# A change to a kernel

A Trainium2 kernel in raw Bass. Each change is traced through the code before it is run; then its result is given, and at the end why.

## The inputs

From the reference program:

~~~python
D_MODEL = 1024
BATCH = 1
SEQ = 512
DEPTH = 1
SSD_EXPAND = 2
D_INNER = SSD_EXPAND * D_MODEL
SSD_HEAD_DIM = 64
SSD_HEADS = D_INNER // SSD_HEAD_DIM
SSD_GROUPS = 8
SSD_STATE = 128
SSD_CONV = 5
SSD_CHUNK = 128
CONV_DIM = D_INNER + 2 * SSD_GROUPS * SSD_STATE
ATTN_HEAD_DIM = 64
ATTN_Q_HEADS = D_MODEL // ATTN_HEAD_DIM
ATTN_KV_HEADS = 4
ATTN_WIDTH = ATTN_Q_HEADS * ATTN_HEAD_DIM
KV_WIDTH = ATTN_KV_HEADS * ATTN_HEAD_DIM
WINDOW = 128
BLOCK = 128
N_BUCKETS = 32
MAX_DISTANCE = 128
D_FF = 4 * D_MODEL
EPS = 1e-6
IN_SPLITS = (D_INNER, CONV_DIM, 2 * SSD_HEADS, ATTN_WIDTH, KV_WIDTH, KV_WIDTH, 2 * D_MODEL)
N_IN = sum(IN_SPLITS)
DEPTH_2 = 2
N_A_LAYERS = DEPTH_2 // 2
N_B_LAYERS = DEPTH_2 - N_A_LAYERS
CHUNK = 128
A_WIDTH = 2 * D_MODEL
A_GROUPS = 8
A_GROUP_CH = A_WIDTH // A_GROUPS
HEAD_DIM = 64
N_Q_HEADS = D_MODEL // HEAD_DIM
N_KV_HEADS = 4
Q_PER_KV = N_Q_HEADS // N_KV_HEADS
B_WIDTH = N_Q_HEADS * HEAD_DIM
KV_WIDTH_2 = N_KV_HEADS * HEAD_DIM
def setup_inputs(seed=0):
    out = dict(first_inputs(seed))
    for name, value in second_inputs(seed + 1).items():
        if name != "x":
            out[name + "_2"] = value
    return out
def setup_inputs(seed=0):
    import zlib
    import numpy as np
    out = dict(_drawn_inputs(seed))
    spreads = {}
    factors = {'attn_sink': 8.0, 'a_ln_g_2': 3.626, 'a_ln_b_2': 8.0}
    for name, (base, spread) in spreads.items():
        noise = np.random.default_rng([zlib.crc32(name.encode()), seed]).standard_normal(out[name].shape)
        drawn = base * np.exp(spread * noise) if base else spread * noise
        out[name] = __import__('jax').numpy.asarray(drawn.astype(out[name].dtype))
    for name, factor in factors.items():
        out[name] = (out[name] * factor).astype(out[name].dtype)
    return out
~~~

## The kernel

This version passes the check below. Parts that the changes do not touch are left out, as marked.

~~~python
from contextlib import ExitStack
import math
import numpy as np
import concourse.bass as bass
from concourse import mybir
F32 = mybir.dt.float32
FR = mybir.dt.float32r
ALU = mybir.AluOpType
ACT = mybir.ActivationFunctionType
AX = mybir.AxisListType
P = 128
TOK = 512
NT = TOK // P
DM = 1024
KT = DM // P
NCOL = 512
DI = 2048
G = 8
R = 4
HP = 64
GW = R * HP
NH = G * R
NQ = 16
EPS = 1e-6
NEG = -1.0e30
P_X0, P_Z, P_KV, P_SSD, P_QG, P_GA, P_AO, P_WO = 0, 2, 12, 13, 17, 21, 23, 25
P_MLP, P_V, P_UZ, P_A2O, P_KV2, P_QZ, P_BO, NPAN = 27, 43, 47, 55, 59, 60, 64, 66
O_X0, O_Z, O_KV, O_SSD, O_QG, O_GA, O_AO, O_WO = 0, 2, 12, 13, 15, 19, 21, 23
O_MLP, O_V, O_UZ, O_A2O, O_KV2, O_QZ, O_BO = 25, 37, 41, 49, 51, 52, 56
PC = {}
_n = 0
for _name, _w in (("pre_mix", 8), ("pre_mlp", 8), ("a_pre", 8), ("kv_norm", 8), ("b_pre", 8), ("ssd_norm", 16),
                  ("conv_w", 160), ("conv_b", 32), ("d_skip", 32), ("a_log", 64), ("dt_bias", 64),
                  ("sink1", 16), ("sink2", 16), ("b_s", 8)):
    PC[_name] = _n
    _n += _w
NPAR = _n
C_ID, C_U, C_L, C_SLOPE = 0, 128, 256, 384
NCONST = 400
class Chain:
    def __init__(self, eng, sem):
        self.eng, self.sem, self.n, self.i, self.n0, self.per = eng, sem, 0, None, 0, 0
    def __call__(self, ins):
        self.n += 1
        ins.then_inc(self.sem, 1)
        v = self.n if self.i is None else self.i * self.per + self.n
        self.eng.wait_ge(self.sem, v)
    def enter(self, i, per):
        self.i, self.per, self.n0 = i, per, self.n
    def leave(self, times):
        assert self.n - self.n0 == self.per, (self.n - self.n0, self.per)
        self.n, self.i = self.n0 + times * self.per, None
def two_blocks(nc, d, out):
    ctx = ExitStack()
    with ctx:
        map_start = (nc.sbuf_base + 31) // 32 * 32
        def at(name, offset, shape, dt=F32):
            return nc.alloc_sbuf_tensor_at(name, shape, dt, offset=map_start + offset)
        def sem(name):
            return ctx.enter_context(nc.semaphore(name))
        KB = 1024
        A0, B0, W0, RAW0, X0, R0, C0 = 0, 32 * KB, 96 * KB, 128 * KB, 144 * KB, 160 * KB, 198 * KB
        a_hi = at("a_hi", A0, [P, KT, TOK], FR)
        a_lo = at("a_lo", A0 + 16 * KB, [P, KT, TOK], FR)
        w_hi = at("w_hi", W0, [P, KT, NCOL], FR)
        w_lo = at("w_lo", W0 + 16 * KB, [P, KT, NCOL], FR)
        raw = at("raw", RAW0, [P, KT, NCOL])
        x_res = at("x_res", X0, [P, NT, DM])
        const = at("const", C0, [P, NCONST])
        par = at("par", C0 + 1600, [P, NPAR])
        c_at = C0 + 1600 + 4 * NPAR
        c_at = (c_at + 31) // 32 * 32
# ... lines 73 to 83 left out
        def col(name, i, n=1):
            return par[:, PC[name] + i:PC[name] + i + n]
        xn0 = at("xn0", B0, [P, NT, DM])
        junk0 = at("junk0", B0 + 16 * KB, [P, DM])
# ... lines 88 to 107 left out
        sq_t = at("sq_t", B0 + 62 * KB, [P, GW])
        u_raw = at("u_raw", R0 + 16 * KB, [P, 4, TOK])
        u_acc = at("u_acc", R0 + 24 * KB, [P, 4, TOK])
        e_buf = [at("e_buf0", R0 + 32 * KB, [P, TOK]), at("e_buf1", R0 + 34 * KB, [P, TOK])]
        off_t = at("off_t", R0 + 36 * KB, [P, 2, GW])
# ... lines 113 to 144 left out
        mb = [ctx.enter_context(nc.psum_tensor(f"main{m}", [P, 512], F32)) for m in range(4)]
        ab = [ctx.enter_context(nc.psum_tensor(f"aux{m}", [P, 512], F32)) for m in range(4)]
        cs_dram = nc.dram_tensor("cs_rows", (2, G, R, TOK), F32, kind="Internal").ap()
        rel_dram = nc.dram_tensor("rel_rows", (NQ, P * TOK), F32, kind="Internal").ap()
# ... lines 149 to 153 left out
        bank_free = sem("bank_free")
        def one_up(count):
            return count + 1
        def load_quarter(eng, p, q):
            if isinstance(p, int):
                src = d["w_stream"][p, q]
            else:
                src = d["w_stream"][bass.ds(p, 1), q].rearrange("o p n -> p (o n)")
            eng.dma_start(raw[:, 2 * q:2 * q + 2, :].rearrange("p k n -> p (k n)"), src) \
               .then_inc(raw_landed[q], 16)
        def make_hi(eng, p, k, first=False):
            if k % 2 == 0:
                eng.wait_ge(raw_landed[k // 2], (p + 1) * 16)
            if not first:
                eng.wait_ge(step_done, (p - 1) * 8 + k + 1)
            eng.activation(w_hi[:, k, :], raw[:, k, :], ACT.Copy).then_inc(hi_done, 1)
        def make_lo(eng, p, k):
            eng.wait_ge(hi_done, p * 8 + k + 1)
            eng.tensor_tensor(w_lo[:, k, :], raw[:, k, :], w_hi[:, k, :].bitcast(F32),
                              ALU.subtract).then_inc(lo_done, 1)
        def main_step(eng, p, k, act_hi, act_lo, feature_major, og, first=True, last=True, free_wait=True,
                      before=None, after=None):
            eng.wait_ge(lo_done, p * 8 + k + 1)
            for m in range(4):
                if first and k == 0 and free_wait:
                    eng.wait_ge(bank_free, (og - 1) * 4 + m + 1)
                if before is not None:
# ... lines 181 to 195 left out
        def wait_full(eng, p, og, m):
            if m < 3:
                eng.wait_ge(bank_full, og * 3 + m + 1)
            else:
                eng.wait_ge(step_done, p * 8 + 8)
# ... lines 201 to 207 left out
        dve_chain, act_chain = sem("dve_chain"), sem("act_chain")
        class NormOperand:
            def __init__(self, name, src, outs, tiles=KT, src_col=0, banks=(0, 1)):
                self.src, self.outs, self.tiles, self.src_col, self.banks = src, outs, tiles, src_col, banks
                self.turned, self.hi, self.ready = sem(name + "_turned"), sem(name + "_hi"), sem(name + "_ready")
            def pe(self, eng, ks=None):
                for k in ks if ks is not None else range(self.tiles):
                    b = ab[self.banks[k % 2]]
                    if k >= 2:
                        eng.wait_ge(self.ready, (k - 1) * len(self.outs))
                    for m in range(NT):
                        c = self.src_col + k * P
                        t = eng.transpose(b[:, m * P:m * P + P], self.src[:, m, c:c + P], ident)
                    t.then_inc(self.turned, 1)
            def act(self, eng, ks=None):
                for k in ks if ks is not None else range(self.tiles):
                    eng.wait_ge(self.turned, k + 1)
                    for gain, hi, lo in self.outs:
                        eng.activation(hi(k), ab[self.banks[k % 2]][:, :], ACT.Copy, scale=gain(k)).then_inc(self.hi, 1)
            def dve(self, eng, ks=None):
                for k in ks if ks is not None else range(self.tiles):
                    eng.wait_ge(self.hi, (k + 1) * len(self.outs))
                    for gain, hi, lo in self.outs:
                        eng.scalar_tensor_tensor(lo(k), ab[self.banks[k % 2]][:, :], gain(k), hi(k).bitcast(F32),
                                                 ALU.mult, ALU.subtract).then_inc(self.ready, 1)
        def to_a(gain):
            return (gain, lambda k: a_hi[:, k, :], lambda k: a_lo[:, k, :])
        def to_b(gain):
            return (gain, lambda k: b_hi[:, k, :], lambda k: b_lo[:, k, :])
        norm_sq, norm_ms, norm_rs, norm_xn = sem("norm_sq"), sem("norm_ms"), sem("norm_rs"), sem("norm_xn")
        class RowNorm:
            def __init__(self, i, dst, junk_t, s):
                self.i, self.dst, self.junk, self.s = i, dst, junk_t, s
            def act(self, eng, ready):
                for m in range(NT):
                    ready(eng, m)
                    if m:
                        eng.wait_ge(norm_sq, self.i * NT + m)
                    eng.activation(self.junk[:, :], x_res[:, m, :], ACT.Square,
                                   accum_out=small[:, self.s + m:self.s + m + 1]).then_inc(norm_sq, 1)
            def dve_ms(self, eng):
                eng.wait_ge(norm_sq, self.i * NT + NT)
                v = small[:, self.s:self.s + NT]
                eng.tensor_scalar(v, v, 1.0 / DM, EPS, ALU.mult, ALU.add).then_inc(norm_ms, 1)
            def pool(self, eng):
                eng.wait_ge(norm_ms, self.i + 1)
                v = small[:, self.s:self.s + NT]
                eng.tensor_tensor(v, v, minus_half.broadcast_to((P, NT)), ALU.pow).then_inc(norm_rs, 1)
            def dve_scale(self, eng):
                eng.wait_ge(norm_rs, self.i + 1)
                for m in range(NT):
                    eng.tensor_scalar(self.dst[:, m, :], x_res[:, m, :], small[:, self.s + m:self.s + m + 1], None,
                                      ALU.mult).then_inc(norm_xn, 1)
            def pe_wait(self, eng):
                eng.wait_ge(norm_xn, self.i * NT + NT)
        minus_half = small[:, 0:1]
        res_sq, res_ms, res_rs, res_new, res_gain = sem("res_sq"), sem("res_ms"), sem("res_rs"), sem("res_new"), sem("res_gain")
        class Residual:
            def __init__(self, i, pan, og, gain_row, s, out_panels=2):
                self.i, self.p, self.og, self.gain_row, self.s, self.np = i, pan, og, gain_row, s, out_panels
            def load_gain(self, eng):
                eng.dma_start(g_row[:, :], row_bcast(d[self.gain_row], 0, DM)).then_inc(res_gain, 16)
            def dve_take(self, eng, n, add=False, og=None, p=None):
                og = self.og + n if og is None else og
                p = self.p + (n + 1) * self.np - 1 if p is None else p
                for m in range(NT):
                    wait_full(eng, p, og, m)
                    f = fb[:, m, n * NCOL:(n + 1) * NCOL]
                    if add:
                        eng.tensor_tensor(f, f, mb[m][:, :], ALU.add).then_inc(bank_free, 1)
                    else:
                        eng.tensor_copy(f, mb[m][:, :]).then_inc(bank_free, 1)
            def act_sq(self, eng, n, og=None):
                og = self.og + n if og is None else og
                for m in range(NT):
                    i = n * NT + m
                    eng.wait_ge(bank_free, og * 4 + m + 1)
                    if i:
                        eng.wait_ge(res_sq, self.i * 2 * NT + i)
                    eng.activation(junk[:, 0:NCOL], fb[:, m, n * NCOL:(n + 1) * NCOL], ACT.Square,
                                   accum_out=small[:, self.s + i:self.s + i + 1]).then_inc(res_sq, 1)
            def dve_ms(self, eng, ch):
                eng.wait_ge(res_sq, (self.i + 1) * 2 * NT)
                v, w = small[:, self.s:self.s + NT], small[:, self.s + NT:self.s + 2 * NT]
                ch(eng.tensor_tensor(v, v, w, ALU.add))
                eng.tensor_scalar(v, v, 1.0 / DM, EPS, ALU.mult, ALU.add).then_inc(res_ms, 1)
            def pool(self, eng):
                eng.wait_ge(res_ms, self.i + 1)
                v = small[:, self.s:self.s + NT]
                eng.tensor_tensor(v, v, minus_half.broadcast_to((P, NT)), ALU.pow).then_inc(res_rs, 1)
            def dve_add(self, eng, ch):
                eng.wait_ge(res_rs, self.i + 1)
                eng.wait_ge(res_gain, 16 * (self.i + 1))
                for m in range(NT):
                    f = fb[:, m, :]
                    ch(eng.scalar_tensor_tensor(f, f, small[:, self.s + m:self.s + m + 1], g_row[:, :], ALU.mult, ALU.mult))
                    eng.tensor_tensor(x_res[:, m, :], x_res[:, m, :], f, ALU.add).then_inc(res_new, 1)
                eng.wait_ge(res_new, (self.i + 1) * NT)
            def wait_new(self, eng, m):
                eng.wait_ge(res_new, self.i * NT + m + 1)
        def row_bcast(ap, off, n):
            return bass.AP(ap.tensor, off, [[0, P], [1, n]])
        norm0 = RowNorm(0, xn0, junk0, 4)
        op0 = NormOperand("op0", xn0, [to_a(lambda k: col("pre_mix", k))])
        conv_done, silu_done = sem("conv_done"), sem("silu_done")
        turned = sem("turned")
        aux_free = [sem("aux2_free"), sem("aux3_free")]
        decay_landed = [sem(f"decay_landed{h}") for h in range(R)]
        xdt_done, xw_done, skip_done = sem("xdt_done"), sem("xw_done"), sem("skip_done")
        arg_done, decay_done, t_done = sem("arg_done"), sem("decay_done"), sem("t_done")
        states_full = sem("states_full")
        y_full, off_full, gated = sem("y_full"), sem("off_full"), sem("gated")
        y_sq, y_ms, y_rs, y_normed = sem("y_sq"), sem("y_ms"), sem("y_rs"), sem("y_normed")
        off_scaled = sem("off_scaled")
        op_y = NormOperand("op_y", y_all, [(lambda k: col("ssd_norm", k), lambda k: f_hi[:, k, :], lambda k: f_lo[:, k, :])], tiles=16)
        TILES = [2, 3, 0, 1]
        OFF = [(0, 1), (3, 0), (1, 0), (1, 1), (2, 0), (2, 1)]
        def load_decay(eng, g, r):
            if isinstance(g, int):
                src = bass.AP(cs_dram.tensor, (g * R + r) * TOK, [[0, P], [NH * TOK, 2], [1, TOK]])
            else:
                row = cs_dram[:, bass.ds(g, 1), r, :]
                src = bass.AP(row.tensor, row.offset, [[0, P], [NH * TOK, 2], [1, TOK]])
            eng.dma_start(dmat[r][:, :, :], src).then_inc(decay_landed[r], 16)
        def per_head(arr, c0, cn, dr, g):
            v = arr[:, c0:c0 + cn, dr * NH:dr * NH + NH]
            v = v[:, :, bass.ds(g * R, R)]
            return v.unsqueeze(3).broadcast_to((P, cn, R, HP))
        def y_group(g):
            return y_all[:, :, bass.ds(g * GW, GW)]
        def pe_turn(eng, g, part):
            bank = part % 2
            if not (isinstance(g, int) and part < 2):
                eng.wait_ge(aux_free[bank], g * 5 + part // 2)
            eng.wait_ge(silu_done, g * 4 + part + 1)
            b = ab[2 + bank]
            for c in range(NT):
                cs = slice(c * P, c * P + P)
                if part == 1:
                    x = eng.matmul(b[:, cs], u_acc[:, 2, cs], c_st[:, cs], start=True, stop=True)
                else:
                    x = eng.transpose(b[:, cs], u_acc[:, (2, None, 0, 1)[part], cs], ident)
            x.then_inc(turned, 1)
        def pe_states(eng, g, i):
            if i == 0:
                eng.wait_ge(xw_done, g * 2 + 2)
            eng.wait_ge(aux_free[i % 2], g * 5 + (2 + i // 2))
            for dr in range(2):
                c = i if dr == 0 else 3 - i
                x = eng.matmul(ab[2 + i % 2][:, dr * GW:(dr + 1) * GW], b_tok[:, c, :], xw[:, dr, c, :], start=True, stop=True)
            x.then_inc(states_full, 1)
        def pe_y(eng, g, r):
            eng.wait_ge(t_done, g * 4 + r + 1)
            for c in range(NT):
                for dr in range(2):
                    x = eng.matmul(ab[c // 2][:, (c % 2) * GW + r * HP:(c % 2) * GW + r * HP + HP],
                                   dmat[r][:, dr, c * P:c * P + P], xdt[:, dr, c, r * HP:r * HP + HP],
                                   start=(dr == 0), stop=(dr == 1))
            x.then_inc(y_full, 1)
        def pe_off(eng, g, i):
            bank = (i + 1) % 2
            if i == 0:
                eng.wait_ge(aux_free[0], g * 5 + 4)
            eng.wait_ge(aux_free[bank], g * 5 + (3, 4, 4)[i])
            for n in (2 * i, 2 * i + 1):
                c, dr = OFF[n]
                h = c - 1 if dr == 0 else 2 - c
                x = eng.matmul(ab[2 + bank][:, (n % 2) * GW:(n % 2) * GW + GW], c_st[:, c * P:c * P + P], hst[:, h, dr, :],
                               start=True, stop=True)
            x.then_inc(off_full, 1)
        v_turned, v_in, k_cur_in = sem("v_turned"), sem("v_in"), sem("k_cur_in")
        logits, biased, maxed = sem("logits"), sem("biased"), sem("maxed")
        exp_done, sink_exp, den_done = sem("exp_done"), sem("sink_exp"), sem("den_done")
        p_turned, p_in, values, att_out = sem("p_turned"), sem("p_in"), sem("values"), sem("att_out")
        class Attention:
            def __init__(self, i, width, o, sink):
                self.b, self.w, self.o, self.sink = 2 * i, width, o, sink
            def span(self, c):
                lo = max(c - 1, 0)
                hi = min(c + (1 if self.w == 384 else 0), NT - 1)
                return lo, hi - lo + 1, (lo - (c - 1)) * P
            def act_take_kv(self, eng, p, og):
                for m in range(4):
                    wait_full(eng, p, og, m)
                    dst = kt_sb[:, m, :] if m < 2 else vt_sb[:, m - 2, :]
                    eng.activation(dst, mb[m][:, :], ACT.Copy).then_inc(bank_free, 1)
            def pe_turn_v(self, eng, og):
                for j in range(2):
                    eng.wait_ge(bank_free, og * 4 + 3 + j)
                    for c in range(NT):
                        t = eng.transpose(ab[j][:, c * P:c * P + P], vt_sb[:, j, c * P:c * P + P], ident)
                    t.then_inc(v_turned, 1)
            def act_v(self, eng):
                for j in range(2):
                    eng.wait_ge(v_turned, self.b + j + 1)
                    eng.activation(v_sb[:, :, j * P:j * P + P], ab[j][:, :].rearrange("p (c n) -> p c n", c=NT),
                                   ACT.Copy).then_inc(v_in, 1)
            def act_take_q(self, eng, j, p, og):
                eng.wait_ge(logits, one_up(j * 32 + self.b * 32))
                eng.activation(k_cur[:, :], kt_sb[:, bass.ds(j, 1), :].rearrange("p o n -> p (o n)"), ACT.Copy).then_inc(k_cur_in, 1)
                for m in range(4):
                    wait_full(eng, p, og, m)
                    eng.activation(q_sb[:, m, :], mb[m][:, :], ACT.Copy, scale=0.125).then_inc(bank_free, 1)
            def pe_logits(self, eng, j, t, c, og):
                half, r = t // 4, t % 4
                if t == 0 and c == 0:
                    eng.wait_ge(bank_free, og * 4 + 4)
                    eng.wait_ge(k_cur_in, j + (self.b + 1))
# ... lines 416 to 424 left out
            def pe_turn_p(self, eng, j, t, c):
                n = j * 32 + (self.b * 32 + t * 4 + c)
                lo, nb, off = self.span(c)
                eng.wait_ge(exp_done, one_up(n + 1))
                eng.wait_ge(p_in, one_up(n))
                for b in range(nb):
                    x = eng.transpose(ab[2][:, b * P:b * P + P], pr[t % 2][:, c, off + b * P:off + b * P + P], ident)
                x.then_inc(p_turned, 1)
# ... lines 433 to 446 left out
            def dve_logits(self, eng, ch, j, t):
# ... lines 448 to 463 left out
                eng.wait_ge(exp_done, one_up(j * 32 + (self.b * 32 + t * 4)))
                eng.tensor_scalar(ng, mx, sk, -1.0, ALU.max, ALU.mult).then_inc(maxed, 1)
            def sink_col(self, j, t):
                return par[:, bass.ds(j * 8 + PC[self.sink] + t, 1)]
            def act_exp(self, eng, j, t):
# ... lines 469 to 471 left out
                sm = 36 + 4 * (t % 2)
                eng.wait_ge(den_done, one_up(j * 8 + (self.b * 8 + max(t - 1, 0))))
                eng.wait_ge(values, one_up(j * 32 + (self.b * 32 + max(t - 1, 0) * 4)))
                for c in range(NT):
                    eng.activation(pr[t % 2][:, c, 0:self.w], lg[:, c, 0:self.w], ACT.Exp,
# ... lines 477 to 480 left out
            def act_turned(self, eng, j, t):
                for c in range(NT):
                    n = j * 32 + (self.b * 32 + t * 4 + c)
                    lo, nb, off = self.span(c)
                    eng.wait_ge(p_turned, n + 1)
                    if not (t == 0 and c < 2):
                        eng.wait_ge(values, one_up(n - 1))
                    else:
                        eng.wait_ge(values, one_up(j * 32 + self.b * 32))
                    eng.activation(pt[c % 2][:, 0:nb * P], ab[2][:, 0:nb * P], ACT.Copy).then_inc(p_in, 1)
# ... lines 491 to 535 left out
        def ao(k):
            return a_hi[:, k, :], a_lo[:, k, :]
        def bo(k):
            return b_hi[:, k, :], b_lo[:, k, :]
        def y_dst(j, k, in_a, in_b):
            if isinstance(j, int):
                return in_a[:, (j - 2) * 4 + k, :]
            return in_b[:, bass.ds(j * 4 + k, 1), :].rearrange("p o t -> p (o t)")
        def rel_bias(j):
            v = rel_dram[bass.ds(j * 8, 8), :]
            return bass.AP(rel_dram.tensor, v.offset + 127, [[TOK - 1, P], [P * TOK, 8], [1, 384]])
        def gate_bias(j):
            v = d["b_gate"][bass.ds(j * NCOL, NCOL)]
            return bass.AP(v.tensor, v.offset, [[0, P], [1, NCOL]])
# ... lines 550 to 565 left out
        def _(pool):
# ... lines 567 to 575 left out
            with pool.Fori(0, P_Z + 1) as p:
                for k in range(KT):
                    make_lo(pool, p, k)
            def ssd_pool(gp, half):
                g = gp * 2 + half
                for dr in range(2):
# ... lines 582 to 621 left out
        def _(act):
            ch = Chain(act, act_chain)
            def hi(p, ks=range(KT), first=False):
                for k in ks:
                    make_hi(act, p, k, first)
            def load(dst, src, signal):
                act.dma_start(dst, src).then_inc(signal, 16)
            def load_bgate(i):
                load(bgate[:, :], row_bcast(d["b_gate"], i * NCOL, NCOL), bg_landed)
# ... lines 631 to 666 left out
            def take_x(p):
                for m in range(4):
                    wait_full(act, p, p, m)
                    act.activation(u_raw[:, m, :], mb[m][:, :], ACT.Copy).then_inc(bank_free, 1)
            def silu(g, n):
                m = TILES[n]
                act.wait_ge(conv_done, g * 4 + n + 1)
                act.activation(c_st[:, :] if m == 3 else u_acc[:, m, :], u_acc[:, m, :], ACT.Silu).then_inc(silu_done, 1)
            def take_turned(g, part):
                act.wait_ge(turned, g * 4 + part + 1)
                if part == 0:
                    act.activation(b_tok[:, :, :].rearrange("p c n -> p (c n)"), ab[2][:, :], ACT.Copy).then_inc(aux_free[0], 1)
                else:
                    t = part - 2
                    act.wait_ge(skip_done, g)
                    act.activation(x_tok[:, :, t * P:(t + 1) * P], ab[2 + t][:, :].rearrange("p (c n) -> p c n", c=NT), ACT.Copy).then_inc(aux_free[t], 1)
# ... lines 683 to 695 left out
            def ssd_act(gp, half):
                g = gp * 2 + half
                last = isinstance(gp, int) and half == 1
                def slots(a, b):
                    for s in range(a, b):
                        q = half * 12 + s
                        if isinstance(gp, int) and q >= 16:
                            break
                        make_hi(act, gp * 3 + (P_Z + 1 + q // 8), q % 8)
                def decay_exp(r):
                    act.wait_ge(arg_done, g * 4 + r + 1)
                    act.activation(e_buf[r % 2][:, :], e_buf[r % 2][:, :], ACT.Exp).then_inc(decay_done, 1)
                if half == 0:
                    take_x(gp * 3 + 1)
                decay_exp(0)
                decay_exp(1)
                slots(0, 4)
                if half == 1:
                    if last:
                        att1.act_take_kv(act, P_KV, O_KV)
                    else:
                        take_x(gp * 3 + (P_Z + 1))
                decay_exp(2)
                decay_exp(3)
                slots(4, 7)
                if not last:
                    for r in range(R):
                        act.wait_ge(y_full, g * 4 + (r + 1))
                        load_decay(act, g + 1, r)
                slots(7, 8)
                if half == 0:
                    for m in range(4):
                        wait_full(act, gp * 3 + P_Z, gp * 3 + O_Z, m)
                        act.activation(sz[:, m, :], mb[m][:, :], ACT.Silu).then_inc(bank_free, 1)
                if not last:
                    silu(g + 1, 0)
                    silu(g + 1, 1)
                    slots(8, 9)
                    silu(g + 1, 2)
                    silu(g + 1, 3)
                    slots(9, 10)
                    take_turned(g + 1, 0)
                    slots(10, 11)
                    take_turned(g + 1, 2)
                    slots(11, 12)
                    take_turned(g + 1, 3)
                act.wait_ge(gated, g + 1)
                for c in range(NT):
                    if c:
                        act.wait_ge(y_sq, g * 4 + c)
                    act.activation(sq_t[:, :], y_group(g)[:, c, :], ACT.Square,
                                   accum_out=ssq[:, bass.ds(g * NT + c, 1)]).then_inc(y_sq, 1)
            with act.Fori(0, 3) as gp:
                ssd_act(gp, 0)
                ssd_act(gp, 1)
            ssd_act(3, 0)
            ssd_act(3, 1)
            op_y.act(act, [0, 1])
            for k in range(14):
                hi(P_SSD + 1 + k // 8, [k % 8])
                op_y.act(act, [k + 2])
# ... lines 757 to 794 left out
            for k in range(KT):
                hi(P_AO + 2, [k])
                if k >= 3 and k < 7:
                    op_mix.act(act, [k - 3])
            op_mix.act(act, range(4, KT))
# ... lines 800 to 807 left out
            for h in range(2):
                base, ob = P_MLP + 8 * h, O_MLP + 6 * h
                hi(base + 1)
                with act.Fori(0, 4) as i:
# ... lines 812 to 815 left out
                    for m in range(4):
                        act.wait_ge(f_sq, i * 4 + (16 * h + m + 1))
                        act.activation(f_hi[:, bass.ds(i * 4 + m, 1), :].rearrange("p o t -> p (o t)"), relu[:, m, :], ACT.Copy).then_inc(f_act, 1)
                    for k in range(KT):
                        make_hi(act, i + (base + 2), k)
# ... lines 821 to 849 left out
            def take_u(j):
                for m in range(4):
                    wait_full(act, j * 2 + P_UZ, j * 2 + O_UZ, m)
                    act.wait_ge(sp_y, one_up(j * 4))
                    act.activation(gu[:, m, :], mb[m][:, :], ACT.Gelu_apprx_tanh).then_inc(bank_free, 1)
            def take_z(j):
                for m in range(4):
                    wait_full(act, j * 2 + (P_UZ + 1), j * 2 + (O_UZ + 1), m)
                    act.wait_ge(yt_turned, one_up(j * 4))
                    act.activation(sz2[:, m, :], mb[m][:, :], ACT.Silu).then_inc(bank_free, 1)
            def y_hi(j):
                for k in range(4):
                    act.wait_ge(yt_turned, one_up(j * 4 + k + 1))
                    dst = y_dst(j, k, a_hi, b_hi)
                    act.activation(dst, ab[k % 2][:, :], ACT.Copy).then_inc(yt_hi, 1)
# ... lines 865 to 897 left out
            with act.Fori(0, 2) as j:
# ... lines 899 to 907 left out
                for m in range(4):
                    act.wait_ge(bank_free, j * 8 + (4 * (O_QZ + 1) + m + 1))
                    act.wait_ge(z_gate, one_up(j * 4))
                    act.activation(gt[:, m, :], mix[:, m, bass.ds(j * NCOL, NCOL)], ACT.Tanh, scale=0.5).then_inc(z_tanh, 1)
            op_o2.act(act)
            act.wait_ge(z_gate, one_up(8))
# ... lines 914 to 918 left out
        def _(pe):
            def panel(p, og, operand, feature_major, ready=None, first=True, last=True, free_wait=True, aux=None, k_off=0):
                for k in range(KT):
                    if ready is not None:
                        pe.wait_ge(*ready(k))
                    h, l = operand(k + k_off)
                    main_step(pe, p, k, h, l, feature_major, og, first, last, free_wait)
                    if aux is not None:
                        aux(k)
            def turned_panel(op, p, og, operand, feature_major, per=1, last=True):
                op.pe(pe, [0, 1])
                panel(p, og, operand, feature_major, ready=lambda k: (op.ready, (k + 1) * per), last=last,
                      aux=lambda k: op.pe(pe, [k + 2]) if k + 2 < KT else None)
# ... lines 932 to 961 left out
            def turn_first(k):
                if k == 4:
                    pe.wait_ge(dt_dve, 4)
                    pe.wait_ge(rel_dve, 1)
                    pe.wait_ge(dt_act, 10)
                    pe_turn(pe, 0, 0)
                    pe_turn(pe, 0, 1)
                if k == 5:
                    pe_turn(pe, 0, 2)
                if k == 6:
                    pe_turn(pe, 0, 3)
            panel(1, 1, ao, True, aux=turn_first)
            def ssd_pe(gp, half):
                g = gp * 2 + half
                last = isinstance(gp, int) and half == 1
# ... lines 977 to 993 left out
            def fo(k):
                return f_hi[:, k, :], f_lo[:, k, :]
            def y_turn(k):
                pe.wait_ge(y_normed, k // 2 + 1)
                op_y.pe(pe, [k])
# ... lines 999 to 1002 left out
                    def under(k, n=n, kp=kp):
                        if n == 0 and 8 * kp + k + 2 < 16:
                            y_turn(8 * kp + k + 2)
                        if n == 1 and kp == 0 and k == 1:
                            att1.pe_turn_v(pe, O_KV)
# ... lines 1008 to 1014 left out
                    def before(m):
                        if t:
                            att.pe_turn_p(pe, j, t - 1, m)
                    def after(m):
                        if t:
                            att.pe_values(pe, j, t - 1, m)
                        if m < 2:
                            att.pe_logits(pe, j, t, m + 2, og)
# ... lines 1023 to 1033 left out
            def turn_mix(k):
                if k == 3:
                    pe.wait_ge(ao_mul, 4)
                if k >= 3 and k < 7:
                    op_mix.pe(pe, [k - 3])
# ... lines 1039 to 1061 left out
            def pe_spatial(j):
                pe.wait_ge(v_norm, NT)
                pe.wait_ge(ws_masked, j + 1)
                pe.wait_ge(yt_ready, one_up(j * 4))
                for c in range(NT):
                    pe.wait_ge(sp_y, one_up(j * 4))
                    for g2 in range(2):
                        x = pe.matmul(ab[c][:, g2 * GW:(g2 + 1) * GW], ws_cur[:, g2, :], vv[:, c, bass.ds(j * NCOL + g2 * GW, GW)],
                                      start=True, stop=True)
                    x.then_inc(sp_full, 1)
            def pe_y_turn(j):
                pe.wait_ge(sp_y, one_up(j * 4 + 4))
                for k in range(4):
                    if k >= 2:
                        pe.wait_ge(yt_ready, one_up(j * 4 + k - 1))
                    for c in range(NT):
                        x = pe.transpose(ab[k % 2][:, c * P:c * P + P], sz2[:, c, k * P:k * P + P], ident)
                    x.then_inc(yt_turned, 1)
# ... lines 1080 to 1087 left out
            def aux_last(k):
                if k == 1:
                    pe_spatial(3)
                if k == 4:
                    pe_y_turn(3)
            for n in range(2):
                for kp in range(2):
                    panel(P_A2O + 2 * n + kp, O_A2O + n, ao if kp else bo, False, first=(kp == 0), last=(kp == 1),
                          ready=(lambda k, kp=kp: (yt_ready, one_up(8 * kp + k + 1))), aux=aux_last if (n, kp) == (0, 0) else None)
            norm3.pe_wait(pe)
            turned_panel(op3, P_KV2, O_KV2, bo, True, per=2)
            att2.pe_turn_v(pe, O_KV2)
            with pe.Fori(0, 2) as j:
# ... lines 1101 to 1106 left out
        def _(dve):
# ... lines 1108 to 1112 left out
            t = [x[:, :, :] for x in sp_t]
            bias = par[:, PC["dt_bias"]:PC["dt_bias"] + 64].unsqueeze(1).broadcast_to((P, NT, 64))
            dve.wait_ge(dt_pe, 2)
            ch(dve.tensor_tensor(t[0], ab[3][:, 0:256].rearrange("p (c h) -> p c h", h=64), bias, ALU.add))
            dve.scalar_tensor_tensor(t[1], t[0], -1.0, t[0], ALU.mult, ALU.max).then_inc(dt_dve, 1)
            dve.wait_ge(dt_act, 3)
            ch(dve.tensor_scalar(t[3], t[2], 2.0, None, ALU.add))
            ch(dve.reciprocal(t[3], t[3]))
            ch(dve.tensor_tensor(t[2], t[2], t[3], ALU.mult))
            ch(dve.tensor_tensor(t[3], t[2], t[2], ALU.mult))
            ch(dve.tensor_scalar(t[4], t[3], 1.0 / 15, None, ALU.mult))
            for n in (13, 11, 9, 7, 5, 3):
                ch(dve.scalar_tensor_tensor(t[4], t[4], 1.0 / n, t[3], ALU.add, ALU.mult))
            ch(dve.scalar_tensor_tensor(t[4], t[4], 1.0, t[2], ALU.add, ALU.mult))
            ch(dve.tensor_scalar(t[4], t[4], 2.0, None, ALU.mult))
            ch(dve.scalar_tensor_tensor(dt_sb[:, :, :], t[0], 0.0, t[4], ALU.max, ALU.add))
            a_row = sp_t[7][:, 0, :].unsqueeze(1).broadcast_to((P, NT, 64))
            dve.scalar_tensor_tensor(t[5], dt_sb[:, :, :], -1.0, a_row, ALU.mult, ALU.mult).then_inc(dt_dve, 1)
            dve.wait_ge(dt_act, 9)
            dve.tensor_tensor(t[6], ab[0][:, 0:256].rearrange("p (c h) -> p c h", h=64), cs_sb[:, :, :], ALU.subtract).then_inc(dt_dve, 1)
            dve.wait_ge(dt_pe, 4)
            dve.tensor_copy(cst_sb[:, :], ab[2][0:64, :]).then_inc(dt_dve, 1)
            dve.wait_ge(rel_pe, 1)
            dve.tensor_copy(rel_row[:, :], ab[3][0:NQ, :]).then_inc(rel_dve, 1)
            def conv(g, taken):
                for n, m in enumerate(TILES):
                    dve.wait_ge(bank_free, taken + (m + 1))
                    u, acc = u_raw[:, m, :], u_acc[:, m, :]
                    def tap(k):
                        return par[:, bass.ds(g * 20 + (PC["conv_w"] + m * 5 + k), 1)]
                    ch(dve.tensor_scalar(acc, u, tap(2), par[:, bass.ds(g * 4 + (PC["conv_b"] + m), 1)], ALU.mult, ALU.add))
                    for k in (0, 1, 3, 4):
                        s = k - 2
                        o0, o1_, i0 = max(0, -s), TOK - max(0, s), max(0, s)
                        ins = dve.scalar_tensor_tensor(acc[:, o0:o1_], u[:, i0:i0 + o1_ - o0], tap(k), acc[:, o0:o1_], ALU.mult, ALU.add)
                        if k == 4:
                            ins.then_inc(conv_done, 1)
                        else:
                            ch(ins)
            def mask_cb(g):
                dve.wait_ge(turned, g * 4 + 2)
                for dr, mask in enumerate((mask_u, mask_l)):
                    i = dve.tensor_tensor(cb_m[:, dr, :].rearrange("p (c l) -> p c l", c=NT), ab[3][:, :].rearrange("p (c l) -> p c l", c=NT),
                                          mask.unsqueeze(1).broadcast_to((P, NT, P)), ALU.mult)
                    if dr:
                        i.then_inc(aux_free[1], 1)
                    else:
                        ch(i)
            conv(0, 0)
            mask_cb(0)
            def ssd_group(gp, half):
                g = gp * 2 + half
                last = isinstance(gp, int) and half == 1
                def decay(r):
                    dm = dmat[r][:, :, :].rearrange("p a (c l) -> p a c l", c=NT)
                    dve.wait_ge(decay_landed[r], g * 16 + 16)
                    for dr in range(2):
                        cs = cs_sb[:, :, bass.ds(g * R + (dr * NH + r), 1)].broadcast_to((P, NT, P))
                        ch(dve.tensor_tensor(dm[:, dr], dm[:, dr], cs, ALU.subtract))
                    dve.tensor_tensor(e_buf[r % 2][:, :], dmat[r][:, 0, :], dmat[r][:, 1, :], ALU.min).then_inc(arg_done, 1)
                def weigh(r):
                    dve.wait_ge(decay_done, g * 4 + r + 1)
                    dve.tensor_tensor(dmat[r][:, :, :], cb_m[:, :, :], e_buf[r % 2][:, :].unsqueeze(1).broadcast_to((P, 2, TOK)), ALU.mult).then_inc(t_done, 1)
                def take_states(i):
                    dve.wait_ge(states_full, g * 3 + (i + 1))
                    bank = ab[2 + i % 2]
                    h = hst[:, i]
                    if i == 0:
                        dve.tensor_copy(h.rearrange("p a n -> p (a n)"), bank[:, :]).then_inc(aux_free[0], 1)
                        dve.wait_ge(aux_free[0], g * 5 + 3)
                        return
                    dd = dec[:, i - 1, :, bass.ds(g * R, R)].unsqueeze(3).broadcast_to((P, 2, R, HP))
                    ch(dve.tensor_tensor(h.rearrange("p a (r q) -> p a r q", r=R), hst[:, i - 1].rearrange("p a (r q) -> p a r q", r=R), dd, ALU.mult))
                    h = h.rearrange("p a n -> p (a n)")
                    dve.tensor_tensor(h, h, bank[:, :], ALU.add).then_inc(aux_free[i % 2], 1)
                    dve.wait_ge(aux_free[i % 2], g * 5 + (3 + i // 2))
                def take_off(i):
                    bank = (i + 1) % 2
                    dve.wait_ge(off_full, g * 3 + (i + 1))
                    for n in (2 * i, 2 * i + 1):
                        c, dr = OFF[n]
                        b = ab[2 + bank][:, (n % 2) * GW:(n % 2) * GW + GW].rearrange("p (r q) -> p r q", r=R)
                        ec = e_cs[:, c, bass.ds(g * R + dr * NH, R)].unsqueeze(2).broadcast_to((P, R, HP))
                        ins = dve.tensor_tensor(off_t[:, n % 2, :].rearrange("p (r q) -> p r q", r=R), b, ec, ALU.mult)
                        if n % 2:
                            ins.then_inc(aux_free[bank], 1)
                            dve.wait_ge(aux_free[bank], g * 5 + (4, 5, 5)[i])
                        else:
                            ch(ins)
                    if i == 0:
                        dve.wait_ge(skip_done, g + 1)
                    for n in (2 * i, 2 * i + 1):
                        y = y_group(g)[:, OFF[n][0], :]
                        ch(dve.tensor_tensor(y, y, off_t[:, n % 2, :], ALU.add))
                dve.wait_ge(aux_free[0], g * 5 + 2)
                dve.wait_ge(aux_free[1], g * 5 + 2)
                for dr in range(2):
                    dve.tensor_tensor(xdt[:, dr].rearrange("p c (r q) -> p c r q", r=R), x_tok[:, :, :].rearrange("p c (r q) -> p c r q", r=R),
                                      per_head(dt_sb, 0, NT, dr, g), ALU.mult).then_inc(xdt_done, 1)
                decay(0)
                decay(1)
                weigh(0)
                weigh(1)
                decay(2)
                decay(3)
                take_states(0)
                take_states(1)
                weigh(2)
                weigh(3)
                take_states(2)
                for i in range(3):
                    take_off(i)
                if not last:
                    conv(g + 1, gp * 12 + (4, 12)[half])
                for t2 in range(2):
                    if t2 == 0:
                        dve.wait_ge(y_full, g * 4 + 4)
                    y2 = y_group(g)[:, 2 * t2:2 * t2 + 2, :]
                    ch(dve.tensor_tensor(y2, y2, ab[t2][:, :].rearrange("p (c n) -> p c n", c=2), ALU.add))
                dve.wait_ge(bank_free, gp * 12 + (4 * O_Z + 4))
                dve.tensor_tensor(y_group(g), y_group(g), sz[:, :, half * GW:(half + 1) * GW], ALU.mult).then_inc(gated, 1)
                if not last:
                    mask_cb(g + 1)
            per = len(TILES) * 4 + 1 + 2 * R + 2 + 3 + 6 + 2
            with dve.Fori(0, 3) as gp:
                ch.enter(gp, 2 * per)
                ssd_group(gp, 0)
                ssd_group(gp, 1)
                ch.leave(3)
            ssd_group(3, 0)
            ssd_group(3, 1)
            dve.wait_ge(y_sq, 4 * G)
            dve.tensor_scalar(ssq[:, :], ssq[:, :], 1.0 / GW, EPS, ALU.mult, ALU.add).then_inc(y_ms, 1)
            dve.wait_ge(y_rs, 1)
            for g in range(G):
                y = y_all[:, :, g * GW:(g + 1) * GW]
                f = ssq[:, g * NT:(g + 1) * NT].unsqueeze(2).broadcast_to((P, NT, GW))
                dve.tensor_tensor(y, y, f, ALU.mult).then_inc(y_normed, 1)
# ... lines 1251 to 1260 left out
            with dve.Fori(0, 2) as j:
# ... lines 1262 to 1272 left out
                for m in range(NT):
                    dve.wait_ge(g_tanh, j * 4 + m + 1)
                    y = mix[:, m, bass.ds(j * NCOL, NCOL)]
                    ch(dve.scalar_tensor_tensor(y, gt[:, m, :], 1.0, y, ALU.add, ALU.mult))
                ch.leave(2)
# ... lines 1278 to 1338 left out
            def spatial(j):
                dve.wait_ge(sp_full, one_up(j * 4))
                dve.tensor_tensor(ws_cur[:, :, :], wsT[:, bass.ds(j * 2, 2), :], mask_u.unsqueeze(1).broadcast_to((P, 2, P)), ALU.mult).then_inc(ws_masked, 1)
                for c in range(NT):
                    dve.wait_ge(sp_full, one_up(j * 4 + c + 1))
                    for g2 in range(2):
                        u = gu[:, c, g2 * GW:(g2 + 1) * GW]
                        ch(dve.scalar_tensor_tensor(u, ab[c][:, g2 * GW:(g2 + 1) * GW], par[:, bass.ds(j * 2 + (PC["b_s"] + g2), 1)], u, ALU.add, ALU.mult))
                    dve.wait_ge(bank_free, j * 8 + (4 * (O_UZ + 1) + c + 1))
                    dve.tensor_tensor(sz2[:, c, :], sz2[:, c, :], gu[:, c, :], ALU.mult).then_inc(sp_y, 1)
            def y_lo(j):
                for k in range(4):
                    dve.wait_ge(yt_hi, j * 4 + k + 1)
                    dve.tensor_tensor(y_dst(j, k, a_lo, b_lo), ab[k % 2][:, :], y_dst(j, k, a_hi, b_hi).bitcast(F32), ALU.subtract).then_inc(yt_ready, 1)
# ... lines 1353 to 1370 left out
            with dve.Fori(0, 2) as j:
# ... lines 1372 to 1377 left out
                for m in range(NT):
                    wait_full(dve, j * 2 + (P_QZ + 1), j * 2 + (O_QZ + 1), m)
                    dve.tensor_copy(mix[:, m, bass.ds(j * NCOL, NCOL)], mb[m][:, :]).then_inc(bank_free, 1)
                for m in range(NT):
                    dve.wait_ge(z_tanh, j * 4 + m + 1)
# ... lines 1383 to 1391 left out
def rel_onehot():
    rel = np.arange(TOK) - 255
    n = np.abs(rel)
    large = 8 + (np.log(np.maximum(n, 1).astype(np.float32) / np.float32(8)) / np.float32(math.log(16)) * np.float32(8)).astype(np.int32)
    bucket = np.where(rel > 0, 16, 0) + np.where(n < 8, n, np.minimum(large, 15))
    hot = np.zeros((33, TOK), np.float32)
    for t in range(TOK):
        hot[bucket[t] if n[t] <= 128 else 32, t] = 1.0
    return hot
def shape_constants():
    c = np.zeros((P, NCONST), np.float32)
    i = np.arange(P)
    c[:, C_ID:C_ID + P] = np.eye(P)
    c[:, C_U:C_U + P] = i[:, None] <= i[None, :]
    c[:, C_L:C_L + P] = i[:, None] >= i[None, :]
    c[:, C_SLOPE:C_SLOPE + NQ] = [-(2.0 ** (-8.0 * (h + 1) / NQ)) for h in range(NQ)]
    dd = P + i[:, None] - np.arange(256)[None, :]
    dist = np.where((dd >= 0) & (dd < P), dd, 1e33).astype(np.float32)
    return c, dist
# ... lines 1411 to 1413 left out
    def add(m, rows=0):
        m = m[rows:rows + DM]
        panels.append(m.reshape(4, 2, P, NCOL).transpose(0, 2, 1, 3).reshape(4, P, 2 * NCOL))
    def q_cols(m, j):
        cut = lambda h: m[:, h * HP:(h + 1) * HP]
        return np.concatenate([cut((2 * j + half) * 4 + r) for r in range(4) for half in range(2)], axis=1)
    def col(m, i, n=NCOL):
        return m[:, i:i + n]
    def x_panel(g):
        add(np.concatenate([col(win, 2048 + g * 256, 256), col(win, 4096 + g * P, P), col(win, 5120 + g * P, P)], axis=1))
# ... lines 1424 to 1467 left out
    par = np.zeros((P, NPAR), np.float32)
    def put(name, v):
        par[:, PC[name]:PC[name] + v.shape[1]] = v
# ... lines 1471 to 1483 left out
def kernel(**inputs):
# ... lines 1485 to 1498 left out
    d = {k: nc.dram_tensor(k + "_in", v.shape, F32, kind="ExternalInput").ap() for k, v in arrays.items()}
    out = nc.dram_tensor("out", (1, TOK, DM), F32, kind="ExternalOutput").ap()
# ... lines 1501 to 1504 left out
~~~

## The check

Each version is built for the chip and then run in the instruction-level simulator with its race detector on. The run must end, and the outputs must be finite and agree with the reference within bounds. A version can fail by a data race, a semaphore race, a deadlock, NaN or inf, wrong values, a read of memory that it has not written, or a refusal by the build. The simulator fills memory that was never written with NaN and refuses most reads of bytes that still belong to an earlier tile.

## Change 1, to the kernel above

~~~diff
--- before.py
+++ after.py
@@ -44,6 +44,12 @@
         self.n += 1
         ins.then_inc(self.sem, 1)
         v = self.n if self.i is None else self.i * self.per + self.n
+        self.eng.wait_ge(self.sem, v)
+    def count(self, ins):
+        self.n += 1
+        ins.then_inc(self.sem, 1)
+    def wait(self, but):
+        v = self.n - but if self.i is None else self.i * self.per + (self.n - but)
         self.eng.wait_ge(self.sem, v)
     def enter(self, i, per):
         self.i, self.per, self.n0 = i, per, self.n
@@ -337,7 +343,7 @@
             return y_all[:, :, bass.ds(g * GW, GW)]
         def pe_turn(eng, g, part):
             bank = part % 2
-            if not (isinstance(g, int) and part < 2):
+            if not (isinstance(g, int) and g == 0 and part < 2):
                 eng.wait_ge(aux_free[bank], g * 5 + part // 2)
             eng.wait_ge(silu_done, g * 4 + part + 1)
             b = ab[2 + bank]
@@ -729,6 +735,7 @@
                         act.activation(sz[:, m, :], mb[m][:, :], ACT.Silu).then_inc(bank_free, 1)
                 if not last:
                     silu(g + 1, 0)
+                    act.wait_ge(off_full, g * 3 + 3)
                     silu(g + 1, 1)
                     slots(8, 9)
                     silu(g + 1, 2)
@@ -1134,21 +1141,25 @@
             dve.tensor_copy(cst_sb[:, :], ab[2][0:64, :]).then_inc(dt_dve, 1)
             dve.wait_ge(rel_pe, 1)
             dve.tensor_copy(rel_row[:, :], ab[3][0:NQ, :]).then_inc(rel_dve, 1)
-            def conv(g, taken):
-                for n, m in enumerate(TILES):
-                    dve.wait_ge(bank_free, taken + (m + 1))
-                    u, acc = u_raw[:, m, :], u_acc[:, m, :]
-                    def tap(k):
-                        return par[:, bass.ds(g * 20 + (PC["conv_w"] + m * 5 + k), 1)]
-                    ch(dve.tensor_scalar(acc, u, tap(2), par[:, bass.ds(g * 4 + (PC["conv_b"] + m), 1)], ALU.mult, ALU.add))
-                    for k in (0, 1, 3, 4):
-                        s = k - 2
-                        o0, o1_, i0 = max(0, -s), TOK - max(0, s), max(0, s)
-                        ins = dve.scalar_tensor_tensor(acc[:, o0:o1_], u[:, i0:i0 + o1_ - o0], tap(k), acc[:, o0:o1_], ALU.mult, ALU.add)
+            def conv(g, taken, pair):
+                def tap(m, k):
+                    return par[:, bass.ds(g * 20 + (PC["conv_w"] + m * 5 + k), 1)]
+                two = TILES[2 * pair:2 * pair + 2]
+                dve.wait_ge(bank_free, taken + (max(two) + 1))
+                for m in two:
+                    ch.count(dve.tensor_scalar(u_acc[:, m, :], u_raw[:, m, :], tap(m, 2), par[:, bass.ds(g * 4 + (PC["conv_b"] + m), 1)],
+                                               ALU.mult, ALU.add))
+                for k in (0, 1, 3, 4):
+                    s = k - 2
+                    o0, o1_, i0 = max(0, -s), TOK - max(0, s), max(0, s)
+                    for m in two:
+                        ch.wait(0 if k == 4 and m == two[1] else 1)
+                        acc = u_acc[:, m, o0:o1_]
+                        ins = dve.scalar_tensor_tensor(acc, u_raw[:, m, i0:i0 + o1_ - o0], tap(m, k), acc, ALU.mult, ALU.add)
                         if k == 4:
                             ins.then_inc(conv_done, 1)
                         else:
-                            ch(ins)
+                            ch.count(ins)
             def mask_cb(g):
                 dve.wait_ge(turned, g * 4 + 2)
                 for dr, mask in enumerate((mask_u, mask_l)):
@@ -1158,7 +1169,8 @@
                         i.then_inc(aux_free[1], 1)
                     else:
                         ch(i)
-            conv(0, 0)
+            conv(0, 0, 0)
+            conv(0, 0, 1)
             mask_cb(0)
             def ssd_group(gp, half):
                 g = gp * 2 + half
@@ -1220,10 +1232,12 @@
                 weigh(2)
                 weigh(3)
                 take_states(2)
+                if not last:
+                    conv(g + 1, gp * 12 + (4, 12)[half], 0)
                 for i in range(3):
                     take_off(i)
                 if not last:
-                    conv(g + 1, gp * 12 + (4, 12)[half])
+                    conv(g + 1, gp * 12 + (4, 12)[half], 1)
                 for t2 in range(2):
                     if t2 == 0:
                         dve.wait_ge(y_full, g * 4 + 4)
~~~

### Trace

1. Hunks in order.
   - `Chain` gains `count` (increment, no wait) and `wait(but)` (wait for `n - but`). They use `dve_chain`.
   - `pe_turn` skips its `aux_free` wait only at g == 0 with part < 2. This touches ab[2], ab[3].
   - ACT waits `off_full` at g*3+3 between `silu(g + 1, 0)` and `silu(g + 1, 1)`. This protects `c_st`.
   - `conv` takes a `pair` and interleaves two tiles. It touches `u_acc`, `u_raw`, `par`, `bank_free`, `conv_done`.
   - The first call becomes two calls.
   - In `ssd_group`, pair 0 moves before `take_off`, and pair 1 stays in the old place.

2. Chain counts. Each pair issues 2 `tensor_scalar` counts and 3*2 taps, giving 8, so two pairs give 16. `per` holds `len(TILES) * 4` = 16 for conv, then 1 + 8 + 2 + 3 + 6 + 2. The `leave` assertion still holds, since both conv calls lie inside the same group.

3. Does every tap wait for its own tile's previous write? Pair 0 starts at n = N.
   - A0 is N+1 and B0 is N+2.
   - k=0: A waits N+1 and becomes N+3. B waits N+2 and becomes N+4.
   - k=1: A waits N+3, B waits N+4, giving N+5 and N+6.
   - k=3: A waits N+5, B waits N+6, giving N+7 and N+8.
   - k=4: A waits `wait(1)` = N+7, which is A's k=3. A increments `conv_done` only, so n stays N+8, and B uses `wait(0)` = N+8, which is B's k=3.

   The special case is exactly right. The intermediate values are met in order because the increments come from one engine, whose queue the Trainium skill's page on PSUM calls strict FIFO, each attached to its engine instruction. In the loop, v = i*per + (n - but), so a middle trip shifts all values by 2*per. Trip 0 has no gap, as n0 is already inside n. After the pair every chained instruction has been waited on, so the next `ch(...)` at N+9 is an ordinary one.

4. The two final taps increment `conv_done` back to back, m=2 then m=3, then 0 then 1. `silu` n waits g*4+n+1 with m = TILES[n] = 2, 3, 0, 1. The order agrees. The k=4 writes have no chain wait, and the next DVE access to those tiles is a group later, behind silu, `pe_turn` and `turned`.

5. `u_raw` readiness. Pair 0 has two = [2, 3] and waits taken + 4; pair 1 has [0, 1] and waits taken + 2, already met. Half 0: taken = 12gp+4, so the wait is for 12gp+8, the fourth increment of `take_x(gp*3+1)`. Half 1: 12gp+16, that of `take_x(gp*3+3)`. First call: 4, from panel 0. Each covers both tiles read.

6. Could the earlier conv block DVE before `take_off`, while ACT or PE needs `take_off`? In half 0, `take_x` comes before `decay_exp(0)`. In half 1, `take_x` comes before `decay_exp(2)`. DVE reaches the moved conv only after `weigh(2)`, which waits `decay_done` g*4+3, an increment ACT issues after `take_x`. The `bank_free` value is therefore reached beforehand. No new blocking here.

7. Does pair 0 overwrite `u_acc` tiles still in use? `u_acc[:, 2]` is read by `pe_turn` parts 0 and 1, and `u_acc[:, 3]` by silu n=1. DVE passed `turned` >= g*4+2 in `mask_cb`, and part 1 itself waited `silu_done` g*4+2. That covers both tiles. Tiles 0 and 1 are read by parts 2 and 3; DVE waits both `aux_free` at g*5+2, after ACT took them.

8. What new freedom does ACT get? `silu(g + 1, 0)` may run while `pe_off` is in progress. It writes `u_acc[:, 2]`; `pe_off` reads `c_st` and `hst`. `silu(g + 1, 1)` writes `c_st`, which `pe_off` reads for all six products. `off_full` rises three times per group, so g*3+3 is reached only when `pe_off(2)` has finished its matmuls. At g=0 the wait is 3, at g=6 it is 21. The write is ordered after every read.

9. Can that ACT wait deadlock? Formerly `silu(g + 1, 0)` waited `conv_done`, which DVE raised only after `take_off(2)`, itself behind `off_full` g*3+3. ACT was therefore held at an earlier line by a stronger condition. Whatever the hidden PE order, nothing before `pe_off(2)` can need later ACT work, or the passing kernel would have stopped. The new wait adds no cycle.

10. PE now gets `silu_done` (g+1)*4+1 possibly before `take_off` has read ab[2], ab[3]. `pe_turn(g+1, 0)` writes ab[2] and needs `aux_free[0]` >= (g+1)*5. The increments of one group on that semaphore are take_turned 0, take_turned 2, take_states 0, take_states 2, take_off 1: five. The last reader of ab[2] is `take_off(1)`, since bank = (i+1)%2. For ab[3]: mask_cb, take_turned 3, take_states 1, take_off 0, take_off 2: five also. In the loop the wait was always present. For the unrolled ssd_pe(3, 0), g+1 = 7 is an int and the wait was skipped; the new condition restores it at 35, reached by groups 0 to 6. `turn_first` with g=0 still skips it for parts 0 and 1, where the explicit `dt_dve` and `rel_dve` waits stand. The change of condition is needed, and is made.

11. Could 35 be unreachable at that point? It needs `take_off(1)` and `take_off(2)` of group 6, which need `pe_off`. By step 9, `pe_off(2)` precedes `pe_turn(7, 0)` on PE, because the old order would have hung otherwise. A turn into ab[2] while DVE reads ab[3] uses separate banks.

12. Later ACT work: `take_turned(g + 1, 0)` writes `b_tok`, last read by `pe_states`, which precede on PE the transpose that ACT waits for. It also comes after silu n=2 and n=3, which need pair 1, so its earliest time still lies after `take_off`. `x_tok` is equally unchanged.

13. Does the next `take_x` overwrite `u_raw` too soon? ACT has passed silu 2 and 3 of that group, so all four `conv_done` increments are in. This stays closed.

14. Aliasing. `u_acc` spans R0+24K to R0+32K; `e_buf` and `off_t` start above it. The offsets of `hst`, `xw` and `c_st` are left out. `xw` is finished at `states_full` g*3+3, but an `hst` placed over `u_acc` would break. No printed line shows such an overlap, so it remains only a residual risk.

15. Operands keep their shapes and engines; `scalar_tensor_tensor` uses SBUF tiles starting at partition 0 with [P, 1] scalars. The arithmetic order within a tile is unchanged, so the values stay the same.

16. Weighing. No fault found. The riskiest accesses are `silu(g + 1, 1)` writing `c_st`, closed by `act.wait_ge(off_full, g * 3 + 3)`, and the turn of group 7 into ab[2], closed by `g == 0 and part < 2`. The forecast is that the version passes, with the unseen placement of `hst` as the remaining doubt.

Verdict before the run: it passes the check (chance of passing: 88 in 100).

### Result

The version passed the check.

## Why change 1 passed

A near version failed with a data race:

~~~text
PsumBankConflict: PSUM bank conflict (core 0): PE WRITE(aux2) and the earlier DVE READ(aux2) both use PSUM bank 6, partitions 0-31, and nothing orders them: the earlier instruction is DVE instruction #454 and engine PE is only synchronized with DVE instructions through #450.
Prior Instruction I-12527 : DVE TensorTensor wait:S[dve_chain]>=282 out=[dt.float32@off_t_101_set+256:[[512, 128], [1, 256]]] in=[dt.float32@aux2_set+256:[[512, 128], [1, 256]], dt.float32@e_cs_59_set+120:[[256, 128], [1, 4], [0, 64]]] op=AluOpType.mult  update:S[aux2_free]++1
[cut]
~~~

From that version to this one:

~~~diff
--- before.py
+++ after.py
@@ -344,5 +344,5 @@
         def pe_turn(eng, g, part):
             bank = part % 2
-            if not (isinstance(g, int) and part < 2):
+            if not (isinstance(g, int) and g == 0 and part < 2):
                 eng.wait_ge(aux_free[bank], g * 5 + part // 2)
             eng.wait_ge(silu_done, g * 4 + part + 1)
~~~

The place most easily broken is the transpose into ab[2] for group 7. `conv(..., 0)` now runs before `take_off`, so `conv_done`, then `silu(g + 1, 0)`, then `silu_done` can reach PE while DVE still reads ab[2]. In the old order that chain came after `take_off` and protected the bank even where `isinstance(g, int) and part < 2` skipped the wait. The new condition skips only at `g == 0`, so group 7 waits for `aux_free[0]` at 7*5 + 0 = 35, five increments for each of groups 0 to 6. The fifth is that of `take_off(1)`.

The near version lacks only `g == 0`. Its message shows the DVE read of aux2 at e_cs offset 120 = 64 + 6*4 + 32, so c = 1, dr = 1, g = 6, which is n = 3 in `take_off(1)`. This instruction increments `aux2_free`, the semaphore that PE did not wait for. The message does not name the PE write beyond aux2, but the one differing line changes only turns with an int g above 0 and part < 2. Of those parts only part 0 writes ab[2], and the turn that follows group 6 is that of group 7.

The rule, from the message and the PSUM page, is that two engines' accesses to one bank and quadrant must be ordered. The matching hazard on ab[3] in part 1 was not run separately.

On a chip. No chip run of this version is shown, and a pass in the simulator leaves that open.

The trace in hindsight. The forecast was right. Step 10 decided it: it counted five increments per group on each `aux_free`, found 35 for group 7, and saw that the early `silu_done` no longer covers `take_off`. The recounted numbers hold: 16 chain counts for the two pairs, N+1 to N+8 within a pair, and `bank_free` at 12gp+8 and 12gp+16. Steps 9, 10 and 11 rested partly on the left-out `ssd_pe`, and step 14 on left-out placements of `hst`, `xw` and `c_st`. The pass settles in the simulator that nothing hangs and that no such overlap does harm.

To carry over. When a producer step is moved ahead of PSUM reads that used to precede it on the same engine, check each wait that was skipped because the old order implied it, above all in unrolled trips where an index test such as `isinstance(g, int)` stands in for "first group".
